# A change to a kernel

A Trainium2 kernel in Tile. Each change is traced through the code before it is run; then its result is given, and at the end why.

## The inputs

From the reference program:

~~~python
D_MODEL = 1024
BATCH = 1
SEQ = 2048
DEPTH = 1
D_MIX = D_MODEL
D_GLA = D_MIX // 2
D_MLA = D_MIX - D_GLA
GLA_HEADS = 4
GLA_DV = D_GLA // GLA_HEADS
GLA_DK = GLA_DV // 2
GLA_QK = GLA_HEADS * GLA_DK
GLA_GATE_RANK = 16
GLA_TAU = 16.0
GLA_CHUNK = 64
MLA_HEADS = 4
MLA_DV = D_MLA // MLA_HEADS
MLA_D_NOPE = 128
MLA_D_ROPE = 64
MLA_Q_RANK = 256
MLA_KV_RANK = 128
ROPE_THETA = 10000.0
Q_BLOCK = 128
RMS_EPS = 1e-6
LN_EPS = 1e-5
DEEPNORM_ALPHA = (2.0 * DEPTH) ** 0.25
DEEPNORM_BETA = (8.0 * DEPTH) ** -0.25
IN_SPLITS = (GLA_QK, GLA_QK, D_GLA, D_GLA, GLA_GATE_RANK, GLA_GATE_RANK,
             MLA_Q_RANK, MLA_KV_RANK, MLA_D_ROPE, D_MLA)
IN_COLS = sum(IN_SPLITS)
kernel_name = "hymba_gla_mla_deepnorm_encoder"
~~~

The reference program's inputs, by name, type and shape:

~~~text
x: float32 [1, 2048, 1024]
positions: int32 [1, 2048]
w_in: float32 [1, 1024, 2528]
gla_wg2_fwd: float32 [1, 16, 256]
gla_bg_fwd: float32 [1, 256]
gla_wg2_bwd: float32 [1, 16, 256]
gla_bg_bwd: float32 [1, 256]
gla_norm_g: float32 [1, 128]
mla_q_norm_g: float32 [1, 256]
mla_w_uq: float32 [1, 256, 768]
mla_kv_norm_g: float32 [1, 128]
mla_w_ukv: float32 [1, 128, 1024]
w_out: float32 [1, 1024, 1024]
ln_g: float32 [1, 1024]
ln_b: float32 [1, 1024]
~~~

## The kernel

This version passes the check below. Parts that the changes do not touch are left out, as marked.

~~~python
import math
from contextlib import ExitStack, contextmanager
import numpy as np
import concourse.bass as bass
import concourse.tile as tile
from concourse import mybir
F32 = mybir.dt.float32
F32R = mybir.dt.float32r
I32 = mybir.dt.int32
AF = mybir.ActivationFunctionType
ALU = mybir.AluOpType
AX = mybir.AxisListType
PSUM = bass.MemoryType.PSUM
DRAM = bass.MemoryType.DRAM
P = 128
# ... lines 16 to 18 left out
NCH = S // P
H = 4
# ... lines 21 to 27 left out
NKT = S // P
# ... lines 29 to 67 left out
PLACE = dict(
# ... lines 69 to 78 left out
    rmax=1.27,
    bmax=1.48,
    tot=11.2,
    tpart=11.25,
    tsum=12.44,
    rcp=13.55,
    keep=14.21,
    oh=12.34,
    ol=12.99,
    y=16.55,
    yc=16.9,
)
PLACE_LAST = dict(
    max=(1.21,) * 7 + (0.72,),
    copy=(0.73,) * 7 + (1.0,),
    sub=(9.67, 8.74, 8.38, 6.77, 10.45, 3.53, 9.53, 5.55),
    exp=(10.14, 9.35, 10.49, 8.31, 13.01, 14.59, 17.1, 18.05),
    hi=(10.43, 11.83, 12.21, 14.39, 15.18, 22.96, 28.7, 34.03),
    lo=(15.35, 16.07, 20.38, 20.41, 24.45, 25.82, 33.5, 36.25),
    pv=(16.29, 16.53, 21.45, 24.62, 26.22, 30.32, 41.89, 43.83),
    acc=(11.54, 13.81, 13.58, 13.82, 21.36, 25.57, 30.56, 39.92),
)
PRE_W, PRE_BLOCK = 4, 9
PLACE_OUT = dict(
    hi0=(-26.0, -16.05, -6.97, 34.17),
    lo0=(-23.84, -12.96, -6.1, 40.96),
    gate=(-20.72, -12.46, -4.41, 43.92),
    hi1=(-19.28, -11.15, 1.03, 47.74),
    lo1=(-16.82, -9.22, 22.19, 48.77),
    pre_hi=1.22,
    pre_lo=3.57,
    w_hi=0.74,
    w_step=6.49,
    w_lo=4.26,
    part=(1.05, 2.03, 5.45, 8.05, 10.24, 17.37, 21.96, 27.24),
    whole=(24.99, 55.73),
# ... lines 115 to 121 stand in the diff
    "tq", "qrTh", "qrTl", "Sf1", "Sf2", "M", "Ob", "oib", "sqO",
    "ss", "rgl", "rgd", "og", "oT", "soT", "gm1", "gm2", "gm3", "gm4", "gmx")
FETCH_C = ("lx", "xh", "xl")
LAST_C = ("ckvTh", "ckvTl", "krT")
KV_LOADS = tuple((2 * s - 4, 2 * s - 2, float(s)) for s in range(2, NCH // 2)) + ((12, 14, 8.27),)
PLACE_C = dict(
    skv=1.6,
    kvx=(1.3, 1.44),
    ipa=(-0.08, 0.695),
    ipb=(-0.014, 0.701),
    ipc=(0.026, 0.723),
    ipd=(0.056, 0.811),
    Ob=(0.141, 0.861),
    tm=(0.532, 1.152),
    pqr=(0.849, 1.355),
    tq=(1.13, 1.56),
    xh=(-0.19, -0.054),
    sqO=(0.272, 0.94),
    rgl=(0.283, 1.029),
    sqm=(0.14, 0.858),
    rml=(0.352, 0.993),
    cq=(0.519, 1.042),
    ckv=(0.513, 1.1),
    vh=(0.732, 1.218),
    krsh=(0.45, 0.972),
    cqTh=(0.624, 1.184),
    ckvTh=(0.64, 1.277),
    krT=(0.848, 1.233),
    qrTh=(1.19, 1.62),
    oT=(0.392, 1.103),
    oib=(0.24, 0.881),
    ss=(0.278, 1.005),
    rgd=(0.359, 1.067),
    og=(0.391, 1.102),
    ssm=(0.277, 0.958),
    rmd=(0.401, 1.006),
    krf=(0.208, 0.848),
    cqTl=(0.758, 1.284),
    ckvTl=(0.687, 1.321),
    qrf=(0.853, 1.411),
    qrTl=(1.26, 1.7),
    xl=(-0.154, 0.109),
    M=(-0.337, 0.299),
    Sf1=(-0.582, 0.202),
    Sf2=(-0.48, 0.285),
    krfa=(0.262, 0.862),
    krsl=(0.456, 1.044),
    vl=(0.859, 1.227),
    qrfa=(0.95, 1.459),
    lS=(-0.504, 0.261),
    lq=(-0.391, -0.03),
    lo=(-0.5, 0.357),
    lu=(0.098, 0.639),
    lx=(-0.578, -0.186),
    soT=(1.119, 1.45),
    pz=(0.25, 0.306, 0.318, 0.429, 0.527, 0.531, 0.557, 0.559),
# ... lines 178 to 184 stand in the diff
    qah=1.501,
    qal=1.59,
    sqa=1.629,
    sqr=(1.4, 1.88),
    lset=-1.3,
    u15=-0.21,
    u14=0.25,
    wS=-0.163,
    wH=0.341,
    wL=0.47,
    pb0=-0.328,
    wa0=0.287,
    wh0=0.516,
    wl0=0.654,
    pb1=-0.256,
    wa1=-0.068,
    wh1=0.165,
    wl1=0.556,
)
PLACE_C_FIRST = dict(
    skv=1.6,
    kvx=(1.18, 1.5),
    ipa=(-1.874, 0.381),
    ipb=(-1.582, 0.655),
    ipc=(-0.643, 0.818),
    ipd=(-0.491, 0.847),
    Ob=(0.066, 0.896),
    tm=(0.445, 1.143),
    pqr=(0.716, 1.336),
    tq=(1.18, 1.53),
    xh=(-0.3, 1.403),
    sqO=(0.469, 0.999),
    rgl=(0.603, 1.027),
    sqm=(0.073, 0.865),
    rml=(0.101, 0.976),
    cq=(0.33, 1.098),
    ckv=(0.414, 1.115),
    vh=(0.521, 1.151),
    krsh=(0.247, 0.988),
    cqTh=(0.547, 1.205),
    ckvTh=(0.483, 1.183),
    krT=(0.871, 1.252),
    qrTh=(1.276, 1.598),
    oT=(0.805, 1.172),
    oib=(0.459, 0.956),
    ss=(0.596, 1.015),
    rgd=(0.636, 1.064),
    og=(0.804, 1.171),
    ssm=(0.095, 0.913),
    rmd=(0.194, 1.009),
    krf=(-0.407, 0.869),
    cqTl=(0.579, 1.316),
    ckvTl=(0.54, 1.33),
    qrf=(0.968, 1.46),
    qrTl=(1.322, 1.703),
    xl=(1.031, 1.013),
    M=(-0.426, 0.04),
    Sf1=(-1.303, -0.0225),
    Sf2=(-0.613, -0.022),
    krfa=(-0.119, 0.94),
    krsl=(0.252, 1.09),
    vl=(0.627, 1.365),
    qrfa=(1.04, 1.476),
    lS=(-1.12, -1.093),
    lq=(-1.8, 0.09),
    lo=(-0.452, -1.813),
    lu=(0.24, -0.036),
# ... lines 252 to 261 stand in the diff
    qah=1.57,
    qal=1.599,
    sqa=1.706,
    sqr=(1.42, 1.92),
)
PLACE_C_LAST = dict(
    ipa=(-0.123, 0.104),
    ipb=(-0.04, 0.303),
    ipc=(-0.004, 0.42),
# ... lines 271 to 302 stand in the diff
    Sf1=(-0.688, -1.423),
    Sf2=(-0.624, 1.82),
# ... lines 305 to 319 stand in the diff
    gmx=(1.265, 1.954),
    sgm=2.042,
    pq=1.525,
    qah=1.948,
    qal=2.911,
    sqa=3.492,
    sqr=(1.6, 3.147),
)
def _trunc(v, bits):
    m, e = math.frexp(v)
    h = math.ldexp(math.floor(m * 2 ** bits), e - bits)
    return h, v - h
class K:
    def __init__(self, tc, ins, out):
        self.tc, self.nc, self.ins, self.out = tc, tc.nc, ins, out
        self.ulate = []
        self.qt = {}
        self.parts = {}
    def hi(self, dst, src, eng="act"):
        nc = self.nc
        if eng == "act":
            return nc.scalar.activation(dst, src, AF.Copy).ins
        else:
            return nc.vector.tensor_copy(dst, src).ins
    def lo(self, dst, src, hi, eng="dve"):
        e = self.nc.vector if eng == "dve" else self.nc.gpsimd
        return e.tensor_tensor(dst, src, hi.bitcast(F32), ALU.subtract).ins
    def after(self, *ins):
        s = ExitStack()
        for i in ins:
            s.enter_context(self.tc.issue_after(i))
        return s
    @contextmanager
    def in_order(self, last, engines=None):
        traced = self.nc.cur_bb.bb.instructions
        end = traced[-1]
        yield
        n = next(k for k in reversed(range(len(traced))) if traced[k] is end) + 1
        for i in traced[n:]:
            if i.engine in (engines or ENGINES):
                if i.engine in last:
                    self.tc.add_manual_dep(i, last[i.engine].name, mybir.DependencyInfo(
                        mybir.DependencyClass.NoSync, mybir.DependencyReason.DATA), reason="in_order")
                last[i.engine] = i
# ... lines 364 to 409 left out
    def load_w(self, pool, stage, src, ncols, tag, k, lo_eng="dve", hi_eng="act", bufs=None):
# ... lines 411 to 413 left out
        self.nc.sync.dma_start(st, src)
# ... lines 415 to 417 left out
    def load_ws(self, pool, srcs, ncols, tag, on_pool=(), high_first=False):
        names = lambda p: [f"{tag}{p}{k}" for k in range(NK)]
        raw = [pool.tile([P, ncols], F32, tag=tag, name=n) for n in names("r")]
        for r, src in zip(raw, srcs):
            self.w_load = self.nc.sync.dma_start(r, src).ins
# ... lines 423 to 428 left out
        for k, n in enumerate(names("l")):
# ... lines 430 to 432 left out
            self.lo(wl, raw[k], wh[k], "pool" if k in on_pool else "dve")
            W.append((wh[k], wl))
        yield W
    def load_x(self, c, name, n=1, parts=1):
        xs = []
        for j in range(n):
            xf = self.xfp.tile([P, NK, P], F32, tag="xf", name=f"{name}f{n * c + j}", bufs=2)
            for k in range(0, NK, NK // parts):
                ks = slice(k, k + NK // parts)
                self.nc.sync.dma_start(xf[:, ks], self.ins["xT"][n * c + j][:, ks])
            xs.append(xf)
        return xs
    def split_x(self, pool, xs, c, name, eng="pool", parts=1):
        n = len(xs)
        xh = pool.tile([P, NK, n, P], F32R, tag="xh", name=f"{name}h{c}", bufs=2)
        xl = pool.tile([P, NK, n, P], F32R, tag="xl", name=f"{name}l{c}", bufs=2)
        for j, xf in enumerate(xs):
            for k in range(0, NK, NK // parts):
                ks = slice(k, k + NK // parts)
                self.hi(xh[:, ks, j], xf[:, ks])
                self.lo(xl[:, ks, j], xf[:, ks], xh[:, ks, j], eng)
        return xh, xl
    def run(self):
        tc, nc, ins = self.tc, self.nc, self.ins
        with ExitStack() as top:
            cp = top.enter_context(tc.tile_pool(name="const", bufs=1))
            self.cp = cp
            dp = top.enter_context(tc.tile_pool(name="scr", bufs=1, space=DRAM))
            self.qd_s = [dp.tile([P, H * P], F32, name=f"qd_s{c}") for c in range(NCH)]
            self.oi_s = [dp.tile([P, H * P], F32, name=f"oi_s{c}") for c in range(NCH)]
            self.su_s = [dp.tile([P, H * P], F32, name=f"su_s{c}") for c in range(NCH)]
            self.u_s = [dp.tile([P, H * P], F32, name=f"u_s{c}") for c in range(NCH)]
            self.qa_s = [[dp.tile([P, H, QB], F32, name=f"q{p}_s{b}") for p in "hl"] for b in range(NQB)]
            self.qr_s = [dp.tile([2, QB // P, P, 256], F32, name=f"qr_s{b}") for b in range(NQB)]
            self.gm_s = [dp.tile([2, H, P, P], F32, name=f"gm_s{s}") for s in range(NCH // 2)]
            self.kv_s = dp.tile([NCH, 3, P, P], F32, name="kv_s")
# ... lines 469 to 474 stand in the diff
            self.ident = ident
            self.gkv_c = cp.tile([P, 1], F32, name="gkv_c")
            self.gn_c = cp.tile([P, 1], F32, name="gn_c")
            self.cw = cp.tile([P, NCH, 3, H], F32, name="cw")
            psum = ExitStack()
            pspool = lambda n: psum.enter_context(tc.tile_pool(name=n, bufs=2, space=PSUM, reuse_waits="tile"))
            self.gp, self.ip, self.tr = pspool("gp"), pspool("ip"), pspool("tr")
            self.xfp = top.enter_context(tc.tile_pool(name="xfp", bufs=2, reuse_waits="tile"))
            edge = top.enter_context(tc.tile_pool(name="edge", bufs=1, side="right"))
            edge.tile([P, 8], F32, name="edge")
            self.keep = top.enter_context(tc.tile_pool(name="keep", bufs=1, side="right", reuse_waits="tile"))
            wgs = ExitStack()
            self.wgp = wgs.enter_context(tc.tile_pool(name="wgp", bufs=2 * NK + 1, side="right", reuse_waits="tile"))
            self.xab = wgs.enter_context(tc.tile_pool(name="xab", bufs=2, side="right"))
            self.wgate = []
            self.wl = None
            self.sweep_a()
            self.wz = top.enter_context(tc.tile_pool(name="wz", bufs=2 * NK + 1, reuse_waits="tile"))
            bcs = ExitStack()
            self.wm = bcs.enter_context(tc.tile_pool(name="wm", bufs=2 * NK + 1, reuse_waits="tile"))
            self.bc = bcs.enter_context(tc.tile_pool(name="bc", bufs=1, reuse_waits="tile"))
            self.wl = bcs.enter_context(tc.tile_pool(name="wl", bufs=2, reuse_waits="tile"))
            self.late_gates()
            wgs.close()
            rp = top.enter_context(tc.tile_pool(name="res", bufs=1, side="right", reuse_waits="tile"))
            self.kvT = rp.tile([P, NKT, 3, P], F32R, name="kvT")
            self.ckvT_h, self.ckvT_l, self.kr = (self.kvT[:, :, i] for i in range(3))
            self.vh = rp.tile([P, NKT, P], F32R, name="vh")
            self.vl = rp.tile([P, NKT, P], F32R, name="vl")
            self.sweep_c()
            bcs.close()
            psum.close()
            self.wof = top.enter_context(tc.tile_pool(name="wof", bufs=PRE_W, side="right", reuse_waits="tile"))
            self.attention()
    def rope_angles(self, pos_i, pos_f, invf, hpi):
# ... lines 510 to 518 left out
        def take(dst, c):
            V.scalar_tensor_tensor(dst, n, -c, dst, ALU.mult, ALU.add)
# ... lines 521 to 560 left out
    def sweep_a(self):
        tc, nc, ins, cp = self.tc, self.nc, self.ins, self.cp
        with ExitStack() as ctx:
# ... lines 564 to 581 left out
            with tc.tile_pool(name="sta", bufs=1, reuse_waits="tile") as sta:
# ... lines 583 to 587 left out
                for g, (_, n) in enumerate(A_GROUPS):
# ... lines 589 to 618 left out
            cst = dict(Sb=Sb, mask=mask, rmask=rmask, wg=wg, g1=g1, tr=tr, gp=gp)
            rope = self.rope_angles(pos_i, pos_f, invf, hpi)
            ch = self.ch = [dict(cst, c=NCH - 1 - i, i=i, lr=lrs[i % 2]) for i in range(NCH)]
# ... lines 622 to 629 left out
            def step(i, steps):
                def after(g, k):
                    for n, d, *count in steps.get((g, k), ()):
                        j = {"prev": i - 1, "cur": i, "next": i + 2}[d]
                        if n == "ld":
                            if j < NCH:
                                next(self.ga_ld(j))
                            elif j == NCH:
                                self.xb = self.load_x(NCH - 1, "xb")
                        elif n == "rope":
                            next(tables, None)
                        elif count:
                            some(n, j, *count)
                        elif (n, j) in begun:
                            for _ in begun.pop((n, j)):
                                pass
                        else:
                            run(n, j)
                for g in range(3):
                    for k in self.products(ch[i], g, after):
                        pass
                    after(g, NK - 1)
                if i and ch[i]["c"] not in LATE_GATES:
                    for k in self.gate_products(ch[i]["c"], *ch[i]["x"], ip):
                        after(3, k)
# ... lines 655 to 660 left out
            for k, raw in enumerate(self.wgr):
                nc.sync.dma_start(raw, ins["wB"][k, :, 0:512])
            self.wgh = [self.wgp.tile([P, 512], F32R, tag="wg", name=f"wgh{k}") for k in range(NK)]
            gens, last = {}, {}
            for t in ORDER_A.split():
# ... lines 666 to 668 left out
                with self.in_order(last):
# ... lines 670 to 673 left out
            for i in range(4, NCH):
                c = ch[i]["c"]
                with self.in_order(last):
# ... lines 677 to 683 left out
                with self.after(ch[i]["zdone"]):
# ... lines 685 to 689 left out
            with self.in_order(last):
# ... lines 691 to 698 left out
            with self.after(ch[i]["Aset"]):
# ... lines 700 to 702 left out
    def products(self, d, g, after=lambda g, k: None):
# ... lines 704 to 711 left out
        for k in range(NK):
# ... lines 713 to 715 left out
            if k < NK - 1:
                after(g, k)
# ... lines 718 to 728 left out
    def ga_lr(self, d):
        pt, lr = d["pt", 0], d["lr"]
        with self.after(*([self.first_lr] if d["i"] == 0 else [])):
# ... lines 732 to 744 left out
    def turn(self, d, n, src):
        t = d["g1"].tile([P, H, 2, 32], F32, tag=f"{n}x", name=f"{n}x_{d['c']}")
        self.nc.vector.transpose(t.rearrange("p h a t -> p (h a t)"), src)
        dst = self.qk_s["qk".index(n)][d["c"]].rearrange("(a r) h (b t) -> b r h a t", a=2, b=4)
        for b in range(4):
            self.nc.sync.dma_start(dst[b], t[32 * b:32 * b + 32])
# ... lines 751 to 754 left out
    def ga_qx(self, d):
        self.turn(d, "q", d["pt", 0][:, 32:288])
        yield
    def ga_kx(self, d):
        self.turn(d, "k", d["pt", 1][:, 0:256])
# ... lines 760 to 906 left out
    def ga_kx2(self, d):
        t = d["g1"].tile([P, H, 4, 32], F32, tag="ktx", name=f"ktx_{d['c']}")
        self.nc.vector.transpose(t.rearrange("p h a s -> p (h a s)"), d["kd"].rearrange("p h s -> p (h s)"))
        dst = self.kt_s[d["c"]].rearrange("(a r) h (b t) -> b r h a t", a=4, b=4)
        for b in range(4):
            self.nc.sync.dma_start(dst[b], t[32 * b:32 * b + 32])
# ... lines 913 to 926 left out
    def ga_intra(self, d):
        nc, c = self.nc, d["c"]
        Ap = d["gp"].tile([P, 2, H, P], F32, tag="gp", name=f"Ap{c}")
        for h in range(H):
            for j, r in enumerate((slice(0, 64), slice(64, 128))):
# ... lines 932 to 983 left out
    def late_gates(self):
# ... lines 985 to 996 left out
        with self.after(self.w_load):
# ... lines 998 to 1009 left out
    def blocks_of(self, src):
        v = src.rearrange("i (b r) m t -> m r (i b) t", b=4)
        return [(slice(32 * m, 32 * m + 32), v[m]) for m in range(4)]
# ... lines 1013 to 1015 left out
    def sweep_c(self):
        with ExitStack() as ctx:
            self.w1 = ctx.enter_context(self.tc.tile_pool(name="wk2", bufs=1, reuse_waits="tile"))
            self.sm = ctx.enter_context(self.tc.tile_pool(name="smc", bufs=2, reuse_waits="tile"))
            chunks = [dict(c=c, j=c % 2, st=c // 2) for c in range(NCH)]
            steps = [dict(st=st, ch=chunks[2 * st:2 * st + 2]) for st in range(NCH // 2)]
# ... lines 1022 to 1025 left out
            def put(n, st, fn, *a, j=None):
                last = st == len(steps) - 1
                p = st == len(steps) - 2 and PLACE_C_PRE.get(n) or PLACE_C[n]
                p = (last and PLACE_C_LAST.get(n)) or (not st and PLACE_C_FIRST.get(n)) or p
                todo.append((st + (p if j is None else p[j]), len(todo), fn, a))
            for n in SETUP_C:
                put(n, 0, getattr(self, "su_" + n))
            for s in steps:
                for n in range(8):
                    put("pz", s["st"], self.c_pz, s, n, j=n)
                for n in STEP_C:
                    put(n, s["st"], getattr(self, "c_" + n), s)
                for j in range(2):
                    put("sqr", s["st"], self.c_sqr, s, j, j=j)
                if s["st"] < len(steps) - 1:
                    put("skv", s["st"], self.c_skv, s)
            for d in chunks:
                for n in range(4):
                    put("ip" + "abcd"[n], d["st"], self.c_ip, d, n, j=d["j"])
                for n in CHUNK_C:
                    late = d["st"] == len(steps) - 1
                    if n in (LAST_C if not late else ("kvx",)):
                        continue
                    if (d["st"] or n not in FETCH_C) and (d["c"] < NCH - 1 or n not in ("Sf1", "Sf2")):
                        put(n, d["st"], getattr(self, "c_" + n), d, j=d["j"])
            for a, b, place in KV_LOADS:
                todo.append((place, len(todo), self.kv_load, (slice(a, b),)))
            for i, place in enumerate((8.23, 9.35)):
                todo.append((place, len(todo), self.fetch, (i,)))
            last = dict(self.tail)
            for _, _, fn, a in sorted(todo, key=lambda e: e[:2]):
                with self.in_order(last):
                    fn(*a)
    def su_lset(self):
        nc, ins, w1 = self.nc, self.ins, self.w1
        self.gq = self.bc.tile([P, 2], F32, name="gq")
        self.gkv_b = w1.tile([P, H, P], F32, tag="oT", name="gkv_b", bufs=2)[:, 0]
# ... lines 1063 to 1131 left out
    def c_sgm(self, s):
        self.nc.sync.dma_start(self.gm_s[s["st"]].rearrange("j h p f -> p (j h) f"),
# ... lines 1134 to 1144 left out
    def c_qal(self, s):
        s["ql"] = []
        for n in range(2):
            hs = slice(2 * n, 2 * n + 2)
            s["ql"].append(self.w1.tile([P, 2, 256], F32R, tag="og", name=f"qal{s['st']}_{n}", bufs=2))
            self.lo(s["ql"][n], s["pq"][:, hs], s["qh"][:, hs])
    def c_sqa(self, s):
# ... lines 1152 to 1154 left out
        for n, t in enumerate(s["ql"]):
# ... lines 1156 to 1176 left out
    def c_sqm(self, d):
        sq = self.w1.tile([P, 256], F32, tag="sqm", name=f"sqm{d['c']}")
        ss = d["ssm"] = self.sm.tile([P, 2], F32, tag="ssm", name=f"ssm{d['c']}")
        Ac = self.nc.scalar
        Ac.activation(sq, d["pm"][:, 0:256], AF.Square, accum_out=ss[:, 0:1])
        Ac.activation(sq[:, 0:P], d["pm"][:, 256:384], AF.Square, accum_out=ss[:, 1:2])
    def c_ssm(self, d):
        for i, n in ((0, 256), (1, 128)):
            ss = d["ssm"][:, i:i + 1]
            self.nc.vector.tensor_scalar(ss, ss, 1.0 / n, RMS_EPS, ALU.mult, ALU.add)
    def c_rml(self, d):
        d["rm"] = self.rsqrt_a(self.sm, d["ssm"], 2, f"rm{d['c']}", d["pm"][:, 448:])
    def c_rmd(self, d):
        d["rm"] = self.rsqrt_b(*d["rm"])
    def c_cq(self, d):
        d["cq"] = self.w1.tile([P, 256], F32, tag="cq", name=f"cq{d['c']}")
        self.nc.scalar.activation(d["cq"], d["pm"][:, 0:256], AF.Copy, scale=d["rm"][:, 0:1])
    def c_ckv(self, d):
        d["ckv"] = self.w1.tile([P, P], F32, tag="ckv", name=f"ckv{d['c']}")
        self.nc.scalar.activation(d["ckv"], d["pm"][:, 256:384], AF.Copy, scale=d["rm"][:, 1:2])
    def c_krf(self, d):
        d["kr"] = self.w1.tile([P, 1, 64], F32, tag="krf", name=f"krf{d['c']}")
# ... lines 1199 to 1206 left out
    def c_vh(self, d):
        self.hi(self.vh[:, d["c"]], d["ckv"])
    def c_vl(self, d):
        self.lo(self.vl[:, d["c"]], d["ckv"], self.vh[:, d["c"]], "pool")
    def c_kvx(self, d):
        s = d["step"]
        if "kvx" not in s:
            s["kvx"] = self.w1.tile([P, 2, 3, P], F32, tag="kvx", name=f"kvx{d['st']}")
        for i, src in enumerate((self.vh[:, d["c"]], self.vl[:, d["c"]], d["krs"].rearrange("p a d -> p (a d)"))):
            self.nc.vector.transpose(s["kvx"][:, d["j"], i], src.bitcast(F32))
    def c_skv(self, s):
        c = 2 * s["st"]
        self.nc.sync.dma_start(self.kv_s[c:c + 2].rearrange("c i p f -> p (c i) f"),
                               s["kvx"].rearrange("p a i f -> p (a i) f"))
    def kv_load(self, cs):
        for r, src in self.blocks_of(self.kv_s[cs].rearrange("c i p (m t) -> (c i) p m t", t=32)):
            self.nc.sync.dma_start(self.kvT[r, cs].rearrange("p c i (b t) -> p (c i b) t", t=32).bitcast(F32), src)
    def c_tm(self, d):
        tp = d["tm"] = self.tr.tile([P, 4, P], F32, tag="tr", name=f"tm{d['c']}")
        src = (d["cq"][:, 0:P], d["cq"][:, P:2 * P])
        if d["st"] == NCH // 2 - 1:
            src += d["ckv"], d["krs"].rearrange("p a d -> p (a d)").bitcast(F32)
        for i, e in enumerate(src):
# ... lines 1230 to 1245 left out
    def c_pqr(self, d):
        pq = d["pqr"] = self.tr.tile([P, 512], F32, tag="tr", name=f"pqr{d['c']}")
# ... lines 1248 to 1251 left out
    def c_qrf(self, d):
        d["qr"] = self.w1.tile([P, H, 64], F32, tag="qrf", name=f"qrf{d['c']}")
        d["qrt"] = self.rope(d["qr"], d["pqr"][:, :256].rearrange("p (h d) -> p h d", h=H), d["c"], H)
    def c_qrfa(self, d):
        self.nc.gpsimd.tensor_tensor(d["qr"], d["qr"], d["qrt"], ALU.add)
    def c_tq(self, d):
        d["tq"] = self.w1.tile([P, 256], F32, tag="qrx", name=f"qrx{d['c']}")
        self.nc.vector.transpose(d["tq"], d["qr"].rearrange("p h d -> p (h d)"))
    def c_qrTh(self, d):
# ... lines 1261 to 1263 left out
        self.hi(s["qrT"][:, d["j"], 0], d["tq"])
    def c_qrTl(self, d):
        qrT, j = d["step"]["qrT"], d["j"]
        self.lo(qrT[:, j, 1], d["tq"], qrT[:, j, 0])
    def gl_load(self, d, tag, src):
        d[tag] = self.wl.tile([P, H, P], F32, tag=tag, name=f"{tag}{d['c']}", bufs=3 if tag == "ub" else 2)
        self.nc.sync.dma_start(d[tag].rearrange("p h t -> p (h t)"), src[d["c"]])
# ... lines 1271 to 1274 left out
    def c_lo(self, d):
        self.gl_load(d, "oib", self.oi_s)
# ... lines 1277 to 1299 left out
    def c_oib(self, d):
        self.nc.vector.tensor_tensor(d["Ob"], d["Ob"], d["oib"], ALU.add)
    def c_sqO(self, d):
        d["og"] = self.w1.tile([P, H, P], F32, tag="og", name=f"og{d['c']}", bufs=2)
        self.nc.scalar.activation(d["og"], d["Ob"], AF.Square)
    def c_ss(self, d):
        V = self.nc.vector
        ss = d["ss"] = self.sm.tile([P, H], F32, tag="ss", name=f"ss{d['c']}")
        V.tensor_reduce(d["rp"][:, :H], d["og"], AX.X, ALU.add)
        V.tensor_scalar(ss, d["rp"][:, :H], 1.0 / P, RMS_EPS, ALU.mult, ALU.add)
    def c_rgl(self, d):
        d["rg"] = self.rsqrt_a(self.sm, d["ss"], H, f"rg{d['c']}", d["rp"][:, H:])
    def c_rgd(self, d):
        d["rg"] = self.rsqrt_b(*d["rg"])
    def c_og(self, d):
        for h in range(H):
            self.nc.vector.scalar_tensor_tensor(d["og"][:, h], d["Ob"][:, h], d["rg"][:, h:h + 1], d["ub"][:, h],
                                                ALU.mult, ALU.mult)
    def c_oT(self, d):
        f2 = lambda t: t.rearrange("p h t -> p (h t)")
        d["oT"] = self.w1.tile([P, H, P], F32, tag="oT", name=f"oT{d['c']}", bufs=2)
        self.nc.vector.transpose(f2(d["oT"]), f2(d["og"]))
    def c_soT(self, d):
        self.nc.sync.dma_start(self.oa_s[d["c"]].rearrange("h p f -> p h f"), d["oT"])
    def rope(self, dst, src, c, n):
        V = self.nc.vector
        t = self.w1.tile([P, n, 2, 32], F32, tag=f"rope{n}", name=f"rope{n}_{c}")
        s4 = src.rearrange("p h (a d) -> p h a d", a=2)
        cos = self.cos[:, c, None, :].to_broadcast([P, 2 * n, 32])
        V.tensor_tensor(dst.rearrange("p h (a d) -> p (h a) d", a=2),
                        src.rearrange("p h (a d) -> p (h a) d", a=2), cos, ALU.mult)
        sin = self.sin[:, c]
        for a in range(2):
            V.tensor_tensor(t[:, :, a], s4[:, :, 1 - a], sin[:, None, a].to_broadcast([P, n, 32]), ALU.mult)
        return t.rearrange("p h a d -> p h (a d)")
    def silu(self, pool, g, shape, tag, name):
        nc = self.nc
        t = self.sl = pool.tile(shape, F32, tag=tag, name=f"{tag}{name}", bufs=3 if tag == "ub" else 1)
        nc.scalar.activation(t, g, AF.Exp, scale=-1.0)
        yield 0
        nc.scalar.activation(t, t, AF.Ln, bias=1.0)
        yield 1
        nc.scalar.activation(t, t, AF.Exp, scale=-1.0)
        yield 2
        nc.vector.tensor_tensor(t, g, t, ALU.mult)
        yield 3
    def fetch(self, i):
        nc, qp = self.nc, self.wz
        h, b = i % H, i // H
        q = self.qt[i] = []
        for p, src in zip("hl", self.qa_s[b]):
            q.append(qp.tile([P, QB], F32R, tag="wz", name=f"q{p}{i}"))
            nc.sync.dma_start(q[-1].bitcast(F32), src[:, h])
        for n, p in enumerate("hl"):
            q.append(qp.tile([P, QB], F32R, tag="wz", name=f"r{p}{i}"))
            src = self.qr_s[b][n].rearrange("c (b r) (m t) -> m r (c b) t", b=4, t=32)
# ... lines 1356 to 1361 stand in the diff
        V, G, Ac = nc.vector, nc.gpsimd, nc.scalar
        NP = NKT // 2
        with ExitStack() as ctx:
            qp = self.wz
            sp = ctx.enter_context(tc.tile_pool(name="sp", bufs=NP + 4, reuse_waits="tile"))
            bp = ctx.enter_context(tc.tile_pool(name="bp", bufs=2, reuse_waits="tile"))
            bs = ctx.enter_context(tc.tile_pool(name="bs", bufs=2, reuse_waits="tile"))
            bank = lambda n, bufs=1: ctx.enter_context(tc.tile_pool(name=n, bufs=bufs, space=PSUM, reuse_waits="tile"))
            pM, pO, pX, pA, pS = bank("pM"), bank("pO"), bank("pX"), bank("pA"), bank("pS", 2)
            blocks = [(h, b) for b in range(NQB) for h in range(H)]
            nb = len(blocks)
            stt = [dict(s=[None] * NP) for _ in blocks]
            def scores(i, j):
                d = stt[i]
                qh, ql, rh, rl = self.qt[i]
                ps = d["ps", j] = pS.tile([P, 2, QB], F32, tag="pS", name=f"pS{i}_{j}")
                for e in range(2):
                    kh, kl, kr = (t[:, 2 * j + e] for t in (self.ckvT_h, self.ckvT_l, self.kr))
                    mm(ps[:, e], kh, qh, start=True, stop=False)
                    mm(ps[:, e], kh, ql, start=False, stop=False)
                    mm(ps[:, e], kl, qh, start=False, stop=False)
                    mm(ps[:, e], kr, rh, start=False, stop=False)
                    mm(ps[:, e], kr, rl, start=False, stop=True)
            def copy(i, j):
                d = stt[i]
                d["s"][j] = sp.tile([P, 2, QB], F32, tag="s", name=f"s{i}_{j}")
                Ac.activation(d["s"][j], d["ps", j], AF.Copy)
            def smax(i, j):
                d = stt[i]
                s = d["s"][j]
                ps = d["ps", j]
                src = s if i == 0 else ps
                if j == 0:
                    d["rm"] = self.keep.tile([P, QB], F32, tag="rm", name=f"rm{i}")
                    V.tensor_tensor(d["rm"], src[:, 0], s[:, 1], ALU.max)
                else:
                    for e in range(2):
                        V.tensor_tensor(d["rm"], src[:, e], d["rm"], ALU.max)
# ... lines 1400 to 1433 left out
            def acc(i, j):
                d = stt[i]
                s = d["s"][j]
                if j in SUM_DVE or i == nb - 1:
# ... lines 1438 to 1454 left out
            def tot(i):
                d = stt[i]
                if i == nb - 1:
# ... lines 1458 to 1462 left out
            def close(i, shape, name, other):
                p, tag = other if i == nb - 1 else (pX, "x")
# ... lines 1465 to 1470 left out
            def tsum(i):
                d = stt[i]
                if i < nb - 2:
# ... lines 1474 to 1479 left out
            def rcp(i):
                d = stt[i]
                if i < nb - 2:
# ... lines 1483 to 1493 left out
            def turn(i):
                d = stt[i]
                t = pA.tile([P, QB], F32, tag="ap", name=f"rt{i}")
                nc.tensor.transpose(t[0:4, 0:P], d["rc"], self.ident)
                d["rt"] = t[0:4, 0:P]
# ... lines 1499 to 1515 left out
                hs = slice(h * P, (h + 1) * P)
                self.mm3(d["y"], wv_h[:, hs], wv_l[:, hs], d["oh"], d["ol"])
            def yc(i):
                h, b = blocks[i]
                t = bp.tile([P, QB], F32, tag="ofl", name=f"yc{i}", bufs=1)
                Ac.activation(t, stt[i]["y"], AF.Copy)
                nc.sync.dma_start(self.ob_s[b][:, h], t)
            wv = bp.tile([P, H * P], F32, tag="ofl", name="wvf", bufs=1)
            wv_h = bp.tile([P, H * P], F32R, name="wv_h", bufs=1)
            wv_l = bp.tile([P, H * P], F32R, name="wv_l", bufs=1)
            def wv_hi():
                Ac.activation(wv, wv, AF.Copy, scale=self.gkv_c[:, 0:1])
                self.hi(wv_h, wv)
            op = OutProj(self, ctx, qp, bp, sp, pS, pM, pX, pO, pA)
            first = [dict(c=c) for c in range(4)]
            todo = []
            def put(place, fn, *a):
                todo.append((place, len(todo), fn, a))
            def at(f, i, j=None):
                p = PLACE_LAST.get(f, PLACE[f]) if i == nb - 1 else PLACE[f]
                return p[j] if isinstance(p, tuple) else p
            put(0.5, nc.sync.dma_start, wv, self.ins["wv"])
            put(8.6, wv_hi)
            put(9.9, self.lo, wv_l, wv, wv_h, "pool")
            own = (("tot", tot), ("tpart", tpart), ("tsum", tsum), ("rcp", rcp), ("keep", keep), ("oh", oh), ("ol", ol), ("y", y), ("yc", yc))
            own_late = tuple(e for e in own if e[1] not in (keep, tpart))
            for i in range(nb):
                for j in range(NP):
                    t = NP * i + j
                    put(t, scores, i, j)
                    for n, f in (("copy", copy), ("max", smax), ("sub", sub), ("exp", exp), ("hi", phi), ("lo", plo),
                                 ("pv", pv), ("acc", acc)):
                        if n != "acc" or j != SUM_POOL[0] or i == nb - 1:
                            put(t + at(n, i, j), f, i, j)
                put(NP * i + at("acc0", i), acc0, i)
                for n, f in (("tmax", tmax), ("rmax", rmax), ("bmax", bmax)) + {nb - 1: (), nb - 2: own_late}.get(i, own):
# ... lines 1552 to 1557 stand in the diff
                if k < PRE_W:
                    v = NP * (PRE_BLOCK + k)
                    hi, lo = v + out["pre_hi"], v + out["pre_lo"]
                else:
                    hi = end + out["w_hi"] + (k - PRE_W) * out["w_step"]
                    lo = hi + out["w_lo"]
                if k == 0:
                    put(hi - 6, op.fetch_w, k)
                put(hi, op.split_hi, k)
                put(lo, op.split_lo, k)
                if k + 1 < NK:
                    put(lo + 0.01, op.fetch_w, k + 1)
                else:
                    put(max(lo, end + 26) + 0.02, op.load_ln)
                put(end + out["part"][k], lambda k: [op.part(o, k) for o in first[:2]], k)
            for c, o in enumerate(first):
                put(end + (out["lo1"][c - 1] + 0.01 if c else out["hi0"][0] - 6), op.load, o)
                for j in range(2):
                    put(end + out[f"hi{j}"][c], op.hi, o, j)
                    put(end + out[f"lo{j}"][c], op.lo, o, j)
                put(end + out["gate"][c], op.gate, o)
            for c in range(2):
                put(end + out["sum"][c] - 0.01, op.load_res, first[c])
                for n in range(2):
                    put(end + out["sum"][c], op.residual, first[c], n)
                    for k in range(NK):
                        put(end + out["whole"][c] + 0.3 * (NK * n + k), op.part, first[2 + c], k, (n,))
            last = {}
            for _, _, fn, a in sorted(todo, key=lambda e: e[:2]):
                with self.in_order(last):
                    fn(*a)
            late = dict(last)
            fixed = lambda: self.in_order(late, LATE_ORDER)
            rest = {c: o for c, o in enumerate(first)}
            def load(c):
                if c < NCH:
                    rest[c] = dict(c=c)
                    op.load(rest[c])
            def split(c):
                if c < NCH:
                    op.hi(rest[c], 0)
                    op.lo(rest[c], 0)
                    op.gate(rest[c])
                    op.hi(rest[c], 1)
                    op.lo(rest[c], 1)
            with fixed():
                load(4)
                for c in (2, 3):
                    op.load_res(rest[c])
                load(5)
                split(4)
                load(6)
                op.load_res(rest[4])
                for c in (0, 1):
                    op.finish(rest[c])
                split(5)
                load(7)
                op.load_res(rest[5])
                for c in (2, 3):
                    op.residual(rest[c], 0)
                    op.residual(rest[c], 1)
                    if c == 3:
                        split(6)
                    op.finish(rest[c])
            for c in range(4, NCH):
                with fixed():
                    if c > 4:
                        split(c + 2)
                    load(c + 4)
                    if 4 < c < NCH - 1:
# ... lines 1628 to 1634 stand in the diff
                    for f in {4: (tot, oh, ol), 5: (tsum, rcp), 7: (turn, y, rows, yc)}.get(c, ()):
                        f(nb - 1)
class OutProj:
    def __init__(self, kern, ctx, qp, bp, sp, ps, pa, pb, pc, pd):
        self.k, self.nc, self.qp, self.bp, self.sp, self.ps = kern, kern.nc, qp, bp, sp, ps
        self.single = (pa, "mb"), (pb, "x"), (pc, "o"), (pd, "ap")
        self.sm = ctx.enter_context(kern.tc.tile_pool(name="smo", bufs=2, reuse_waits="tile"))
        self.raw, self.W, self.gr = {}, {}, {}
    def slot(self, name, dt=F32):
        return self.sp.tile([P, 2, 512], dt, tag="s", name=name)
    def fetch_w(self, k):
        self.raw[k] = self.k.wof.tile([P, D], F32, tag="raw", name=f"wof{k}", bufs=1)
        self.nc.sync.dma_start(self.raw[k], self.k.ins["wO"][k])
    def w_tile(self, p, k):
        if k < PRE_W:
            return self.k.wof.tile([P, D], F32R, tag=f"w{p}", name=f"wo{p}{k}")
        return self.slot(f"wo{p}{k}", F32R).rearrange("p a d -> p (a d)")
    def split_hi(self, k):
        wh = self.w_tile("h", k)
        if k < NK // 2:
            self.nc.scalar.activation(self.raw[k], self.raw[k], AF.Copy, scale=self.k.gn_c[:, 0:1])
        self.k.hi(wh, self.raw[k])
        self.W[k] = wh,
    def split_lo(self, k):
        wh, = self.W[k]
        wl = self.w_tile("l", k)
        self.k.lo(wl, self.raw[k], wh, "pool")
        self.W[k] = wh, wl
    def load_ln(self):
        self.ln = [self.slot(n) for n in ("lng", "lnb")]
        for t, n in zip(self.ln, ("ln_g", "ln_b")):
            self.nc.sync.dma_start(t, self.k.ins[n].rearrange("p (a d) -> p a d", a=2))
    def load(self, o):
        kern, nc, c = self.k, self.nc, o["c"]
        b, cs = c // 4, slice((c % 4) * P, (c % 4 + 1) * P)
        of = o["of"] = kern.xfp.tile([P, 2, 4, P], F32, tag="xf", name=f"of{c}")
        if c < 4:
            gr = kern.xfp.tile([P, 2, 4, P], F32, tag="xf", name=f"gr{c}")
# ... lines 1673 to 1681 stand in the diff
    def gate(self, o):
        of, gr = o["of"], o["gr"]
        for n in range(2):
            self.nc.gpsimd.tensor_tensor(of[:, 1], of[:, 1], gr[:, n], ALU.mult)
    def hi(self, o, j):
        o["oh"].append(self.qp.tile([P, 4, P], F32R, tag="wz", name=f"oh{o['c']}_{j}"))
        self.k.hi(o["oh"][j], o["of"][:, j])
    def lo(self, o, j):
        o["ol"].append(self.qp.tile([P, 4, P], F32R, tag="wz", name=f"ol{o['c']}_{j}"))
        self.k.lo(o["ol"][j], o["of"][:, j], o["oh"][j], "pool")
    def load_res(self, o):
        c = o["c"]
        o["xr"] = self.bp.tile([P, 2, 512], F32, tag="pl", name=f"xr{c}", bufs=3)
        self.nc.sync.dma_start(o["xr"], self.k.ins["x"][c * P:(c + 1) * P].rearrange("p (a d) -> p a d", a=2))
    def banks(self, o):
        c = o["c"]
        if c < 2 or c % 2:
            ps = self.ps.tile([P, 2, 512], F32, tag="pS", name=f"po{c}")
            return [ps[:, 0], ps[:, 1]]
        return [p.tile([P, 512], F32, tag=t, name=f"p{t}{c}") for p, t in self.single[:2]]
    def part(self, o, k, ns=(0, 1)):
        wh, wl = self.W[k]
        if "ps" not in o:
            o["ps"] = self.banks(o)
        for n in ns:
            self.k.mm3(o["ps"][n], o["oh"][k // 4][:, k % 4], o["ol"][k // 4][:, k % 4], wh[:, n * 512:(n + 1) * 512],
                       wl[:, n * 512:(n + 1) * 512], start=(k == 0), stop=(k == NK - 1))
    def product(self, o):
        if o["c"] == NCH - 1:
            return self.last_product(o)
        for n in range(2):
            for k in range(NK):
                self.part(o, k, (n,))
            if o["c"] % 2 == 0:
                self.residual(o, n)
        if o["c"] % 2:
            self.residual(o, 0)
            self.residual(o, 1)
    def last_product(self, o):
        c = o["c"]
        tiles = [self.ps.tile([P, 2, 512], F32, tag="pS", name=f"po{c}")[:, 0]]
# ... lines 1723 to 1726 left out
        for i, cs in enumerate((slice(0, 512), slice(512, 768), slice(768, 1024))):
# ... lines 1728 to 1743 left out
    def finish(self, o):
        kern, nc, sm = self.k, self.nc, self.sm
# ... lines 1746 to 1753 left out
        rs = kern.rsqrt(sm, u, 1, f"ln{c}")
        for n in range(2):
            V.scalar_tensor_tensor(rr[:, n], rr[:, n], rs, self.ln[1][:, n], ALU.mult, ALU.add)
            nc.sync.dma_start(kern.out[c * P:(c + 1) * P, n * 512:(n + 1) * 512], rr[:, n])
def layouts(inputs):
# ... lines 1759 to 1762 left out
    q, k, v, gate, lrf, lrb, cq, ckv, kr, mg = (slice(cols[i], cols[i + 1]) for i in range(10))
# ... lines 1764 to 1768 left out
    for n, (c0, m) in enumerate(A_GROUPS):
        a[f"wA{n}"] = wA[:, :, c0:c0 + m]
    a["wB"] = cat(gate, cq, ckv, kr, mg).reshape(NK, P, 1472)
# ... lines 1772 to 1819 left out
~~~

## The check

Each version is built for the chip and then run in the instruction-level simulator with its race detector on. The run must end, and the outputs must be finite and agree with the reference within bounds. A version can fail by a data race, a semaphore race, a deadlock, NaN or inf, wrong values, a read of memory that it has not written, or a refusal by the build. The simulator fills memory that was never written with NaN and refuses most reads of bytes that still belong to an earlier tile. Tile gives a tile its slot at its first write; tiles of one tag take their slots in the order in which the code first writes them, while other ready work may be reordered; a deadlock over slots is found when the kernel is built.

## Change 1, to the kernel above

~~~diff
--- before.py
+++ after.py
@@ -115,7 +115,16 @@
     sum=(38.16, 49.19),
 )
 SETUP_C = ("lset", "u15", "u14", "wS", "wH", "wL", "pb0", "wa0", "wh0", "wl0", "pb1", "wa1", "wh1", "wl1")
-PLACE_C_PRE = dict(cqTl=(0.758, 1.185), tq=(1.186, 1.56), qrf=(0.853, 1.4305))
+PLACE_C_PRE = dict(
+    cqTl=(0.758, 1.185),
+    tq=(1.44, 1.56),
+    qrTh=(1.441, 1.62),
+    qrTl=(1.442, 1.7),
+    sqr=(1.443, 1.88),
+    qrf=(0.853, 1.45),
+    kvx=(1.06, 1.48),
+    soT=(1.119, 1.3),
+)
 STEP_C = ("sgm", "pq", "qah", "qal", "sqa")
 CHUNK_C = ("lx", "xh", "xl", "lS", "lq", "lo", "lu", "sqm", "ssm", "rml", "rmd", "cq", "ckv", "krf", "krfa",
     "krsh", "krsl", "vh", "vl", "kvx", "tm", "cqTh", "cqTl", "ckvTh", "ckvTl", "krT", "pqr", "qrf", "qrfa",
@@ -178,7 +187,7 @@
     gm1=(0.45, 0.823),
     gm2=(0.46, 0.826),
     gm3=(0.47, 0.829),
-    gm4=(0.5, 0.832),
+    gm4=(0.745, 0.832),
     gmx=(0.76, 0.835),
     sgm=1.17,
     pq=1.435,
@@ -252,10 +261,10 @@
     lx=(-3.463, 0.129),
     soT=(1.342, 1.45),
     pz=(-0.249, -0.195, -0.111, -0.018, 0.405, 0.452, 0.485, 0.622),
-    gm1=(0.53, 0.643),
-    gm2=(0.55, 0.815),
-    gm3=(0.56, 0.82),
-    gm4=(0.61, 0.83),
+    gm1=(0.623, 0.643),
+    gm2=(0.6231, 0.815),
+    gm3=(0.6232, 0.82),
+    gm4=(0.65, 0.83),
     gmx=(0.81, 0.835),
     sgm=1.056,
     pq=1.431,
@@ -271,32 +280,32 @@
     ipd=(0.042, 0.445),
     Ob=(0.0, 0.425),
     tm=(0.495, 1.083),
-    pqr=(0.749, 1.284),
+    pqr=(0.86, 1.284),
     tq=(0.95, 2.1),
     xh=(-0.262, -0.109),
-    sqO=(0.15, 0.435),
-    rgl=(0.229, 0.457),
-    sqm=(0.101, 0.657),
-    rml=(0.187, 0.878),
-    cq=(0.463, 1.041),
-    ckv=(0.35, 1.075),
+    sqO=(0.15, 0.4265),
+    rgl=(0.229, 0.429),
+    sqm=(0.101, 0.525),
+    rml=(0.187, 0.535),
+    cq=(0.4275, 0.61),
+    ckv=(0.4295, 1.075),
     vh=(0.865, 1.252),
     krsh=(0.33, 0.782),
     cqTh=(0.52, 1.143),
     ckvTh=(0.714, 1.558),
     krT=(0.677, 1.11),
     qrTh=(1.065, 2.174),
-    oT=(0.337, 0.509),
-    oib=(0.063, 0.43),
-    ss=(0.188, 0.454),
-    rgd=(0.332, 0.461),
-    og=(0.336, 0.508),
-    ssm=(0.1025, 0.733),
-    rmd=(0.29, 1.022),
-    krf=(0.187, 0.6),
+    oT=(0.4285, 0.432),
+    oib=(0.063, 0.426),
+    ss=(0.188, 0.428),
+    rgd=(0.25, 0.43),
+    og=(0.26, 0.431),
+    ssm=(0.1025, 0.53),
+    rmd=(0.427, 0.605),
+    krf=(0.24, 0.6),
     cqTl=(0.598, 1.211),
     ckvTl=(0.88, 1.703),
-    qrf=(0.795, 1.556),
+    qrf=(0.875, 1.556),
     qrTl=(1.081, 2.186),
     xl=(-0.244, 0.2),
     M=(-0.531, -0.11),
@@ -305,15 +314,15 @@
     krfa=(0.255, 0.636),
     krsl=(0.395, 0.879),
     vl=(0.968, 2.242),
-    qrfa=(0.871, 2.029),
+    qrfa=(0.88, 2.029),
     lS=(-0.721, -0.203),
     lq=(-0.357, 0.05),
     lo=(-0.14, 0.045),
-    lu=(0.281, 0.47),
+    lu=(0.02, 0.2),
     lx=(-0.48, -0.573),
     soT=(1.29, 2.304),
     pz=(0.572, 0.578, 0.707, 0.845, 0.918, 1.023, 1.1, 1.22),
-    gm1=(0.9, 1.309),
+    gm1=(0.855, 1.309),
     gm2=(0.91, 1.608),
     gm3=(1.2, 1.859),
     gm4=(1.26, 1.953),
@@ -469,6 +478,7 @@
             self.oa_s = [dp.tile([H, P, P], F32, name=f"oa_s{c}") for c in range(NCH)]
             self.qk_s = [[dp.tile([64, H, P], F32, name=f"{n}_s{c}") for c in range(NCH)] for n in ("qx", "kx")]
             self.kt_s = [dp.tile([P, H, P], F32, name=f"kt_s{c}") for c in range(NCH)]
+            self.og_s = [dp.tile([P, 2, H, P], F32, name=f"og_s{c}") for c in range(NCH)]
             self.r_s = [dp.tile([1, H, QB], F32, name=f"r_s{b}") for b in range(NQB)]
             self.ob_s = [dp.tile([P, H, QB], F32, name=f"ob_s{b}") for b in range(NQB)]
             ident = cp.tile([P, P], F32, name="ident")
@@ -1356,6 +1366,10 @@
             for r in range(4):
                 nc.sync.dma_start(q[-1][32 * r:32 * r + 32].rearrange("p (c t) -> p c t", t=32).bitcast(F32),
                                   src[2 * h + r % 2])
+    def place_blocks(self, c):
+        for n, scr in enumerate((self.oa_s[c], self.gm_s[c // 2][c % 2])):
+            for r, src in self.blocks_of(scr.rearrange("h p (m t) -> h p m t", t=32)):
+                self.nc.sync.dma_start(self.og_s[c][r, n].rearrange("p h (b t) -> p (h b) t", t=32), src)
     def attention(self):
         tc, nc = self.tc, self.nc
         mm = nc.tensor.matmul
@@ -1552,6 +1566,8 @@
                     put(NP * i + NP - 1 + at(n, i), f, i)
                 if i + 2 < nb:
                     put(NP * i + 4.05, self.fetch, i + 2)
+            for c in range(NCH):
+                put(NP * min(c, nb - 2) + 6.05, self.place_blocks, c)
             out = PLACE_OUT
             end = NP * nb
             for k in range(NK):
@@ -1628,7 +1644,8 @@
                         op.load_res(rest[c + 1])
                     op.product(rest[c])
                     if c == 6:
-                        turn(nb - 2)
+                        with self.after(*last.values()):
+                            turn(nb - 2)
                         rows(nb - 2)
                     op.finish(rest[c])
                 with self.after(*last.values()), fixed():
@@ -1673,9 +1690,8 @@
         else:
             gr = self.gr[c % 2] = self.gr.get(c % 2) or self.slot(f"gr{c}").rearrange("p a (b d) -> p a b d", b=4)
         o["gr"] = gr
-        for dst, scr in ((of, kern.oa_s[c]), (gr, kern.gm_s[c // 2][c % 2])):
-            for r, src in kern.blocks_of(scr.rearrange("h p (m t) -> h p m t", t=32)):
-                nc.sync.dma_start(dst[r, 0].rearrange("p h (b t) -> p (h b) t", t=32), src)
+        nc.sync.dma_start(of[:, 0], kern.og_s[c][:, 0])
+        nc.sync.dma_start(gr[:, 0], kern.og_s[c][:, 1])
         nc.sync.dma_start(gr[:, 1], kern.r_s[b][:, :, cs].to_broadcast([P, 4, P]))
         nc.sync.dma_start(of[:, 1], kern.ob_s[b][:, :, cs])
         o["oh"], o["ol"] = [], []
~~~

### Trace

1. The hunks, in order.
- `PLACE_C_PRE` (step 6): new places for `tq`, `qrTh`, `qrTl`, `sqr`, `qrf`, `kvx`, `soT`; tags `qrx`, `qrf`, `kvx`, `oT`, the `qrT` tile.
- `PLACE_C`: `gm4` of the even chunk, 0.5 to 0.745.
- `PLACE_C_FIRST`: `gm1` to `gm4` of the even chunk later.
- `PLACE_C_LAST`: `pqr`, `sqO`, `rgl`, `sqm`, `rml`, `cq`, `ckv`, `oT`, `oib`, `ss`, `rgd`, `og`, `ssm`, `rmd`, `krf`, `qrf`, `qrfa`, `lu`, `gm1`.
- `run`: sixteen DRAM tiles `og_s`, [P, 2, H, P].
- New `place_blocks(c)`: eight DRAM-to-DRAM DMAs on SP, scheduled in `attention`.
- `turn(nb - 2)` inside `self.after(*last.values())`.
- `OutProj.load`: two plain DMAs from `og_s` replace eight blocked ones.

2. Step 6, query path, times absolute (6 + place). Chunk 12: `qrf` 6.853, `qrfa` 6.95, `tq` 7.44, `qrTh` 7.441, `qrTl` 7.442, `sqr` 7.443. Chunk 13: `qrf` 7.45, `qrfa` 7.459, `tq` 7.56, `qrTh` 7.62, `qrTl` 7.7, `sqr` 7.88. The tag `qrf` shows no `bufs` and its pool has one, so does `qrf13` wait on a reader later on the same engine? Its slot is freed by `tq12` at 7.44, before 7.45. `qrx` is freed by `qrTl12` at 7.442, before `tq13`. `qrf14`, now 7.875, follows `tq13` at 7.56. The move of `qrf13` past 7.44 is needed, and it is there.

3. The PSUM tag `tr` has two slots. Order of first writes: `tm13` 7.152, `pqr13` 7.355, `tm14` 7.495, `pqr14` 7.86, `tm15` 8.083, `pqr15` 8.284. `tm14` needs `tm13` read out: `cqTh13` 7.184, `cqTl13` 7.185. `pqr14` needs `qrf13` at 7.45. `tm15` needs `pqr14` or `tm14` read out: `qrf14`, 7.875, or `ckvTl14`, 7.88, the last reader of `tm14`. `pqr15` needs both, and `qrf14` at 7.875 follows its source `pqr14` at 7.86. Every release stands before its claim.

4. `kvx` of step 6: 7.06 and 7.48. Sources for chunk 12: `vh` 6.732, `vl` 6.859, `krsh` 6.45, `krsl` 6.456; for chunk 13: 7.218, 7.227, 6.972, 7.044. The `kvx` slot is freed by step 5's `skv` at 6.6. `c_skv` at 7.6 reads both halves after they are written, and `kv_load` of (12, 14) is at 8.27. `krsh14` at 7.33 and `krsh15` at 7.782 follow `kvx12` and `kvx13`, so a two-slot `krs` would also be free; its allocation is left out.

5. `oT` and `og`, two slots each. `soT12` 7.119 and `soT13` 7.3 free the `oT` slots before `oT14` 7.4285 and `oT15` 7.432. With the old default `soT13` would stand at 7.45, after `oT15`; the PRE entry settles that. `og14` is first written by `sqO` 7.15 and last read by `oT14`; `og15` by `sqO` 7.4265 and `oT15` 7.432. Step 6's `qal` claims two `og` slots at 7.59, after both.

6. Last step, the normalisation chains. Chunk 15: `Ob` 7.425, `oib` 7.426, `sqO` 7.4265, `ss` 7.428, `rgl` 7.429, `rgd` 7.43, `og` 7.431, `oT` 7.432: each reader after its writer. Chunk 14: `sqm` 7.101, `ssm` 7.1025, `rml` 7.187, `rmd` 7.427, `cq` 7.4275, `ckv` 7.4295. Chunk 15 again: `ipd` 7.445 closes `pm`, then `sqm` 7.525, `ssm` 7.53, `rml` 7.535, `rmd` 7.605, `cq` 7.61. `cq15` follows the last reader of `cq14`, `tm14` 7.495. `ckv15` 8.075 follows `vl14` 7.968. `krf14` 7.24 precedes `krfa14` 7.255 and follows `krsl13` 7.044.

7. Could the reciprocal-root tiles of `rm` and `rg` share a two-slot tag, so that `rgl15` (ACT, 7.429) waits on `ckv14` (ACT, 7.4295), which reads `rm14`? The allocation is left out. In the passing order `rgl15` stood at 7.457 and `cq14`, another ACT reader of `rm14`, at 7.463; with such sharing `og14`, at 7.336 there and 7.26 now, would still free the slot of `rg14` before `rgl15`. A shared two-slot tag would therefore close no cycle here.

8. `lu14` 7.02 and `lu15` 7.2 claim `ub` slots, three of them. Held before: 11, 12, 13. `og11` at 6.102 frees the first, `og12` at 6.391 the second. `og14` 7.26 and `og15` 7.431 come after their loads. Tile puts the wait on each DMA.

9. The gates. In the default step `gm4` of the even chunk at 0.745 stands between `gm3` 0.47 and `gmx` 0.76, and `gm1` of the odd chunk comes at 0.823, so one chunk still finishes first. In the last step `gm1` 0.855 follows `pz[3]` 0.845, as 0.9 did; no `pz` lies between the two places.

10. In the first step the order becomes `gm1..3` of chunk 0 at 0.623 to 0.6232, `gm1` of chunk 1 at 0.643, `gm4` of chunk 0 at 0.65. This interleaving is new. `silu` is a generator with a local `t`, so if the gate steps run through it, its last line `nc.vector.tensor_tensor(t, g, t, ALU.mult)` still names chunk 0's tile. If both chunks share one slot, `gm1` of chunk 1 waits for `gmx` of chunk 0 at 0.81; that was so before (0.643 against 0.81), and the DVE `gm4` at 0.65 needs only `gm3`, ahead of the waiting ACT instruction. No cycle arises.

11. One doubt remains: `silu` also sets `self.sl`, and a left-out `c_gm4` that took `self.sl` would now get chunk 1's tile. If the gate steps run through `silu`, `gmx` itself cannot read it, since at 0.81 it would already name chunk 1's tile in the passing code. The lines that capture it are left out. This stays a modest risk.

12. PSUM for `pz`: could the later `gm4` hold a bank that PE wants? If each half of `pz` had its own `ip` slot, the first step would already cycle in the passing code: `pz[4]` 0.405 would wait for `gm4` 0.61, behind `ckvTl` 0.54, which needs `tm` 0.445 on PE after `pz[4]`. That reading is excluded. If one tile serves both halves, its release is at the odd `gmx`, 0.835, unmoved.

13. `place_blocks`. `scr` is [4, 128, 128]; `blocks_of` gives four sources of [32, 16, 32]. `og_s[c][r, n]` is [32, 4, 128], viewed as [32, 16, 32]; h step 128 and b step 32 merge. The permutation is the one the old `load` wrote into SBUF. n = 0 takes `oa_s`, n = 1 `gm_s`, and `load` reads [:, 0] into `of`, [:, 1] into `gr`: same shapes, [P, 4, P]. The two slots and four row blocks cover every byte of `og_s[c]`.

14. Order of those bytes. With nb = 16 and NP = 8, chunk 0 is placed at 6.05, chunk 1 at 14.05, chunks 14 and 15 at 118.05. `load(0)` is at 128 - 26 - 6 = 96, `load(1)` at 111.19, `load(2)` at 118.79, `load(3)` at 150.2, the rest after the loop. The writers `c_soT` and `c_sgm` are traced in `sweep_c`. The Trainium skill's DMA page says the same queue does not order a DMA that reads what another wrote; the completion wait does. These are DRAM pool tiles, whose read-after-write Tile tracks and waits on, just as the scratch reads replaced here depended on it.

15. `turn(nb - 2)` traces one PE transpose; the new edge is from the last PE instruction of the main list, traced earlier. An edge from earlier to later closes no cycle, and `rows` follows as before.

16. Forecast: a pass. The riskiest new access is `load` reading `og_s`, closed by `put(NP * min(c, nb - 2) + 6.05, self.place_blocks, c)`, always traced before it. The remaining risks are the first-step gate interleaving of step 11, which would give wrong values, and a slot deadlock through a left-out tag.

Verdict before the run: it passes the check (chance of passing: 82 in 100).

### Result

The version passed the check. It also gave the right result on a Trainium2 chip.

## Why change 1 passed

A near version deadlocked:

~~~text
DeadlockException: Deadlock detected!
Tile oT15_6502 (needed by I-6503, InstStreamTranspose from kernel.py::1330) is waiting for a slot of tag 'oT' of pool 'wk2' (bufs=2); all of that tag's slots are held by oT13_6396, oT14_6485.
If the tiles on a line above must be live at the same time, raise bufs= for their tag or give some of them another tag.
  line 1832, in kernel: build(nc, arrays)
  line 1825, in build: with tile.TileContext(nc) as tc:
~~~

From that version to this one:

~~~diff
--- before.py
+++ after.py
@@ -124,4 +124,5 @@
     qrf=(0.853, 1.45),
     kvx=(1.06, 1.48),
+    soT=(1.119, 1.3),
 )
 STEP_C = ("sgm", "pq", "qah", "qal", "sqa")
~~~

The place most easily broken is the two-slot `oT` tag in the last step. `oT15` is written on VectorE at 7 + 0.432 = 7.432. `oT14` (7.4285) holds one slot until `soT14` at 8.29, so `oT15` needs the slot of `oT13`, whose reader is `soT13`.

The entry `soT=(1.119, 1.3)` puts `soT13` at 7.3, after its source `oT13` at 7.103 and before `oT15`. Without it the default `soT=(1.119, 1.45)` of `PLACE_C` applies in step 6 and gives 1.45, thus 7.45, behind `oT15`.

The near version differs only by that entry. Its message names `oT15` waiting, with the slots held by `oT13` and `oT14`.

The likely closing edge: `in_order` keeps each engine's instructions in list order. `tq12` (7.44) and `qrTl12` (7.442) stand behind `oT15` on VectorE; `sqr12` (7.443) sends their result, and `soT13` at 7.45 would follow it on the SP queue. The body of `c_sqr` and the list `ENGINES` are left out, so this link is inferred.

The deciding rule, that a tile waits for a slot held by an earlier tile of its tag, comes from the message; the fixed order comes from the code.

The trace in hindsight. Step 5 decided it: it put `soT13` at 7.45 by default and noted that the PRE entry moves it to 7.3, before `oT15` at 7.432. It did not trace why a later `soT13` would close a cycle.

Step 12 is false in one link: "behind `ckvTl` 0.54". `ckvTl` is in `LAST_C`, which the loop skips in every step but the last, so the first step has none. `cqTl` at 0.579 stands there instead, before the old `gm4` at 0.61.

Step 15 gives too broad a reason in "An edge from earlier to later closes no cycle". The fixed-order edges of `in_order` also run from earlier to later, and together with a slot wait they would close the cycle inferred above.

Steps 7, 10, 11 and 12 rested on left-out allocations or bodies. The pass settles for the simulator the doubt of step 11 over `self.sl`.

To carry over. When hand-placed instructions with a fixed order per engine are moved, check for each tag that the read freeing a slot is placed before the next claim, or at least not behind work that waits on that claim's engine.
